# A change to a kernel

A Trainium2 kernel in raw Bass. Each change is traced through the code before it is run; then its result is given, and at the end why.

## The inputs

From the reference program:

~~~python
D_MODEL = 1024
BATCH = 1
SEQ = 256
DEPTH = 2
N_A_LAYERS = DEPTH // 2
N_B_LAYERS = DEPTH - N_A_LAYERS
CONV_WIDTH = 31
CONV_CH = D_MODEL
N_HEADS = 16
N_KV_GROUPS = 4
HEADS_PER_GROUP = N_HEADS // N_KV_GROUPS
HEAD_DIM = 64
CMP_LEN = 32
CMP_STRIDE = 16
SLC_LEN = 64
SLC_TOP_N = 16
WINDOW = 512
PHI_HIDDEN = 2 * HEAD_DIM
Q_BLOCK = 64
N_BRANCH = 3
N_EXPERTS = 16
N_EXPERT_GROUPS = 4
EXPERTS_PER_GROUP = N_EXPERTS // N_EXPERT_GROUPS
TOP_K = 2
D_EXPERT = 512
EPS = 1e-6
NEG_BIG = -1e30
kernel_name = "conv_nsa_yoco_moe_trunk"
_drawn_inputs = setup_inputs
def setup_inputs(seed: int = 0) -> dict:
    key = jax.random.key(seed)
    ks = jax.random.split(key, 32)
    nrm = jax.random.normal
    f32 = jnp.float32
    res = (2.0 * DEPTH) ** -0.5
    qg = N_HEADS * HEAD_DIM + N_BRANCH * N_HEADS
    return {
        "x": nrm(ks[0], (BATCH, SEQ, D_MODEL), f32),
        "a_norm": 1.0 + 0.01 * nrm(ks[1], (N_A_LAYERS, D_MODEL), f32),
        "a_w_in": nrm(ks[2], (N_A_LAYERS, D_MODEL, 2 * CONV_CH), f32) * D_MODEL ** -0.5,
        "a_dw": nrm(ks[3], (N_A_LAYERS, CONV_WIDTH, CONV_CH), f32) * CONV_WIDTH ** -0.5,
        "a_dw_bias": 0.01 * nrm(ks[4], (N_A_LAYERS, CONV_CH), f32),
        "a_conv_norm": 1.0 + 0.01 * nrm(ks[5], (N_A_LAYERS, CONV_CH), f32),
        "a_w_out": nrm(ks[6], (N_A_LAYERS, CONV_CH, D_MODEL), f32) * CONV_CH ** -0.5 * res,
        "kv_norm": 1.0 + 0.01 * nrm(ks[7], (D_MODEL,), f32),
        "w_kv": nrm(ks[8], (D_MODEL, 6 * N_KV_GROUPS * HEAD_DIM), f32) * D_MODEL ** -0.5,
        "cmp_pe": 0.1 * nrm(ks[9], (2, CMP_LEN, HEAD_DIM), f32),
        "phi_w1": nrm(ks[10], (2, CMP_LEN * HEAD_DIM, PHI_HIDDEN), f32) * (CMP_LEN * HEAD_DIM) ** -0.5,
        "phi_b1": 0.01 * nrm(ks[11], (2, PHI_HIDDEN), f32),
        "phi_w2": nrm(ks[12], (2, PHI_HIDDEN, HEAD_DIM), f32) * PHI_HIDDEN ** -0.5,
        "k_norm": 1.0 + 0.01 * nrm(ks[13], (N_BRANCH, HEAD_DIM), f32),
        "b_norm": 1.0 + 0.01 * nrm(ks[14], (N_B_LAYERS, D_MODEL), f32),
        "b_w_in": nrm(ks[15], (N_B_LAYERS, D_MODEL, qg), f32) * D_MODEL ** -0.5,
        "b_q_norm": 1.0 + 0.01 * nrm(ks[16], (N_B_LAYERS, HEAD_DIM), f32),
        "b_w_out": nrm(ks[17], (N_B_LAYERS, N_HEADS * HEAD_DIM, D_MODEL), f32) * (N_HEADS * HEAD_DIM) ** -0.5 * res,
        "ffn_norm": 1.0 + 0.01 * nrm(ks[18], (DEPTH, D_MODEL), f32),
        "router_w": nrm(ks[19], (D_MODEL, N_EXPERTS), f32) * D_MODEL ** -0.5,
        "router_bias": 0.01 * nrm(ks[20], (N_EXPERTS,), f32),
        "moe_w1": nrm(ks[21], (DEPTH, N_EXPERTS, D_MODEL, D_EXPERT), f32) * D_MODEL ** -0.5,
        "moe_w3": nrm(ks[22], (DEPTH, N_EXPERTS, D_MODEL, D_EXPERT), f32) * D_MODEL ** -0.5,
        "moe_w2": nrm(ks[23], (DEPTH, N_EXPERTS, D_EXPERT, D_MODEL), f32) * D_EXPERT ** -0.5 * res,
    }
def setup_inputs(seed=0):
    import zlib
    import numpy as np
    out = dict(_drawn_inputs(seed))
    spreads = {}
    factors = {'a_norm': 3.574,
     'a_conv_norm': 8.0,
     'kv_norm': 7.67,
     'cmp_pe': 2.828,
     'phi_b1': 34.76,
     'k_norm': 7.781,
     'b_norm': 8.0,
     'b_q_norm': 8.0}
    for name, (base, spread) in spreads.items():
        noise = np.random.default_rng([zlib.crc32(name.encode()), seed]).standard_normal(out[name].shape)
        drawn = base * np.exp(spread * noise) if base else spread * noise
        out[name] = __import__('jax').numpy.asarray(drawn.astype(out[name].dtype))
    for name, factor in factors.items():
        out[name] = (out[name] * factor).astype(out[name].dtype)
    return out
~~~

## The kernel

This version passes the check below. Parts that the changes do not touch are left out, as marked.

~~~python
from contextlib import ExitStack
import concourse.bass as bass
from concourse import mybir
F32 = mybir.dt.float32
F32R = mybir.dt.float32r
BF16 = mybir.dt.bfloat16
I32 = mybir.dt.int32
ALU = mybir.AluOpType
ACT = mybir.ActivationFunctionType
AX = mybir.AxisListType
P = 128
SEQ = 256
TC = SEQ // P
D = 1024
KC = D // P
TAPS = 31
HEADS, GROUPS, HPG, DH = 16, 4, 4, 64
CMP_LEN, CMP_STRIDE = 32, 16
NCMP = (SEQ - CMP_LEN) // CMP_STRIDE + 1
CPAD = 32
# ... lines 21 to 29 left out
RAWS, PARTS = 6, 3
# ... lines 31 to 53 left out
class Mem:
    def __init__(self, nc, ctx):
        def sb(name, shape, dt=F32):
            return ctx.enter_context(nc.sbuf_tensor(name, shape, dt))
        self.raw = sb("raw", [P, RAWS, CHUNK])
        self.hi = sb("hi", [P, PARTS, CHUNK], F32R)
        self.lo = sb("lo", [P, PARTS, CHUNK], F32R)
        self.arena = sb("arena", [P, ARENA])
        self.xg = [sb("xg_hi", [P, KC, P], F32R), sb("xg_lo", [P, KC, P], F32R)]
        self.gut = [sb("gut_hi", [P, 2, FC, P], F32R), sb("gut_lo", [P, 2, FC, P], F32R)]
        self.h = sb("h", [P, TC, D])
        self.hn = sb("hn", [P, TC, D])
        self.hnT = [sb("hnT_hi", [P, KC, SEQ], F32R), sb("hnT_lo", [P, KC, SEQ], F32R)]
# ... lines 67 to 69 left out
        self.before = sb("before", [P, P])
# ... lines 71 to 73 left out
        self.cmask = sb("cmask", [P, TC, CPAD])
        self.cvalid = sb("cvalid", [P, TC])
        self.cols = sb("cols", [P, KC, TAPS + 2])
        self.cols2 = sb("cols2", [P, 38])
        self.stat = sb("stat", [P, 8])
        self.rw = [sb("rw_hi", [P, KC, EXPERTS], F32R), sb("rw_lo", [P, KC, EXPERTS], F32R)]
        self.rb = sb("rb", [P, EXPERTS])
        self.wg = [sb("wg_hi", [P, KC, 3 * HEADS], F32R), sb("wg_lo", [P, KC, 3 * HEADS], F32R)]
        self.phi2 = sb("phi2", [P, 2, DH])
# ... lines 83 to 85 left out
        self.gates = sb("gates", [P, TC, 3 * HEADS])
        self.ovf = sb("ovf", [P, 2], I32)
        self.ps = ctx.enter_context(nc.psum_tensor("ps", [P, 8, BANK], F32))
    def at(self, start, *shape):
        n = 1
        for s in shape:
            n *= s
        v = self.arena[:, start:start + n]
        if len(shape) == 1:
            return v
# ... lines 96 to 101 stand in the diff
    return pe.matmul(out, x[1], w[0], start=False, stop=stop)
def both(parts, *index):
    return [p[index] for p in parts]
class Stream:
    def __init__(self, nc, M, sem, tag, off):
        self.nc, self.M, self.off = nc, M, off
        self.landed = [sem(f"{tag}_landed{i}") for i in range(RAWS)]
        self.hi, self.lo, self.used = sem(f"{tag}_hi"), sem(f"{tag}_lo"), sem(f"{tag}_used")
    def load(self, eng, n, src):
        slot = (self.off + n) % RAWS
        dst = self.M.raw[:, slot, :].rearrange("p (k f) -> p k f", k=src.shape[1])
# ... lines 113 to 117 left out
    def split_hi(self, act, j, i):
        slot = (self.off + i) % RAWS
        act.wait_ge(self.landed[slot], self.filled(j, i))
        act.wait_ge(self.used, self.number(j, i) + 1)
        self.nc.scalar.copy(self.M.hi[:, (self.off + i) % PARTS], self.M.raw[:, slot]).then_inc(self.hi, 1)
    def split_lo(self, eng, j, i):
        eng.wait_ge(self.hi, self.number(j, i) + 1)
        x = (self.off + i) % PARTS
        eng.tensor_tensor(self.M.lo[:, x], self.M.raw[:, (self.off + i) % RAWS], self.M.hi[:, x], ALU.subtract
                          ).then_inc(self.lo, 1)
    def parts(self, pe, j, i, k):
        pe.wait_ge(self.lo, self.number(j, i) + 1)
        x = (self.off + i) % PARTS
        return [t[:, x].rearrange("p (k f) -> p k f", k=k) for t in (self.M.hi, self.M.lo)]
    def wait_raw_free(self, sp, j, i):
        sp.wait_ge(self.lo, self.number(j, i) + 1)
    def wait_used(self, eng, j, i):
        eng.wait_ge(self.used, self.number(j, i) + 1 + PARTS)
# ... lines 136 to 168 left out
def norm_act(nc, act, M, s):
    for c in range(TC):
        nc.scalar.activation(M.hn[:, c, :], M.h[:, c, :], ACT.Square, accum_out=M.stat[:, c:c + 1]).then_inc(s.sq, 1)
    act.wait_ge(s.ms, 1)
    nc.scalar.activation(M.stat[:, 4:6], M.stat[:, 2:4], ACT.Sqrt).then_inc(s.sd, 1)
def norm_dve(nc, dve, M, s):
    dve.wait_ge(s.sq, TC)
    nc.vector.tensor_scalar(M.stat[:, 2:4], M.stat[:, 0:2], 1.0 / D, EPS, ALU.mult, ALU.add).then_inc(s.ms, 1)
    dve.wait_ge(s.sd, 1)
    nc.vector.reciprocal(M.stat[:, 6:8], M.stat[:, 4:6]).then_inc(s.rs, 1)
    dve.wait_ge(s.rs, 1)
    dve.wait_ge(s.gain, 16)
    for c in range(TC):
        nc.vector.scalar_tensor_tensor(M.hn[:, c, :], M.h[:, c, :], M.stat[:, 6 + c:7 + c], M.gain[:, :],
                                       ALU.mult, ALU.mult).then_inc(s.hn, 1)
# ... lines 184 to 194 left out
def bank_pair(M, b):
    return M.ps[:, b, :].rearrange("p (k t) -> p k t", k=2)
def part(x, b):
    return x[:, 2 * b:2 * b + 2, :]
def norm_evac_act(nc, act, M, s):
    for b in range(4):
        act.wait_ge(s.tp, b + 1)
        nc.scalar.copy(part(M.hnT[0], b), bank_pair(M, b)).then_inc(s.ev[0], 1)
# ... lines 203 to 209 left out
def conv_phase(nc, M, T, sem, st, nxt, gains):
# ... lines 211 to 218 left out
    chunks, ahead = conv_chunks(T), [job_chunk(T, 0, 0, i) for i in range(RAWS)]
# ... lines 220 to 229 left out
    with nc.Block() as block:
# ... lines 231 to 258 left out
        def _(pool):
# ... lines 260 to 275 left out
            for c in range(TC):
                end = c * P - (CMP_LEN - 1)
# ... lines 278 to 284 left out
        def _(act):
# ... lines 286 to 290 left out
            nc.scalar.copy(M.cols2[:], M.ps[:, 6, 0:38]).then_inc(s_cols, 1)
# ... lines 292 to 298 left out
            for c in range(KC):
# ... lines 300 to 302 left out
                nc.scalar.activation(SIG[:, c % 2], M.ps[:, 4 + c % 2, SEQ:], ACT.Sigmoid).then_inc(s_sig, 1)
# ... lines 304 to 309 left out
            nc.scalar.copy(M.rw[0][:], RW).then_inc(s_smallh, 1)
            nc.scalar.copy(M.wg[0][:], WG).then_inc(s_smallh, 1)
# ... lines 312 to 315 left out
            for c in range(KC):
                act.wait_ge(s_z, c // 4 + 1)
                nc.scalar.activation(SQ[:, c], SQ[:, c], ACT.Silu,
                                     scale=M.cols[:, c, TAPS + 1:TAPS + 2]).then_inc(s_y, 1)
                if c % 2 == 1:
                    act.wait_ge(s_y, c + 1)
                    nc.scalar.copy(M.hnT[0][:, c - 1:c + 1], SQ[:, c - 1:c + 1]).then_inc(s_yh, 1)
            st.split_hi(act, 0, NC - 1)
        @block.vector
        def _(dve):
# ... lines 326 to 330 left out
            for pair in range(KC // 2):
                for c in (2 * pair, 2 * pair + 1):
                    dve.wait_ge(s_sig, c + 1)
                    nc.vector.tensor_tensor(U[:, c, TAPS - 1:], M.ps[:, 4 + c % 2, 0:SEQ], SIG[:, c % 2],
                                            ALU.mult).then_inc(s_glu, 1)
# ... lines 336 to 349 left out
            nc.vector.tensor_scalar(RSTD[:, 0], M.ps[:, 6, 0:SEQ], 1.0 / D, EPS, ALU.mult, ALU.add).then_inc(s_ms, 1)
# ... lines 351 to 353 left out
            dve.wait_ge(s_tap, TAPS * KC)
            for half in range(2):
                cs = slice(4 * half, 4 * half + 4)
                nc.vector.tensor_tensor(SQ[:, cs], ACC[:, cs], RSTD[:, 0].unsqueeze(1).to_broadcast([P, 4, SEQ]),
                                        ALU.mult).then_inc(s_z, 1)
            dve.wait_ge(s_smallh, 2)
            nc.vector.tensor_tensor(M.rw[1][:], RW, M.rw[0][:], ALU.subtract).then_inc(s_smalll, 1)
            nc.vector.tensor_tensor(M.wg[1][:], WG, M.wg[0][:], ALU.subtract).then_inc(s_smalll, 1)
            for p in range(KC // 2):
                cs = slice(2 * p, 2 * p + 2)
                dve.wait_ge(s_yh, p + 1)
                nc.vector.tensor_tensor(M.hnT[1][:, cs], SQ[:, cs], M.hnT[0][:, cs], ALU.subtract).then_inc(s_yl, 1)
            dve.wait_ge(s_out, 1)
            for i in range(4):
                hs = M.h[:, i // 2, (i % 2) * 512:(i % 2 + 1) * 512]
                nc.vector.tensor_tensor(hs, hs, M.ps[:, i, :], ALU.add).then_inc(s_res, 1)
        @block.tensor
        def _(pe):
# ... lines 372 to 379 left out
            pe.sem_inc(st.used, PARTS)
# ... lines 381 to 414 left out
class MoeSems:
    def __init__(self, sem, tag):
        self.silu = sem(f"{tag}_silu")
        self.gu = sem(f"{tag}_gu_free")
        self.turned = sem(f"{tag}_turned_free")
# ... lines 420 to 424 left out
        self.xg = sem(f"{tag}_xg")
        self.scat, self.res = sem(f"{tag}_scatter"), sem(f"{tag}_residual")
# ... lines 427 to 429 left out
        S = M.at(4096, EGROUPS, TC, P)
# ... lines 431 to 434 left out
def route_phase(nc, M, T, sem, layer, gain, next_gain, next_landed):
# ... lines 436 to 455 left out
    CG = TC * EGROUPS
    score, biased, mb, oh1, oh2, cand = (small(x, TC, EXPERTS) for x in ("score", "biased", "mb", "oh1", "oh2", "cand"))
    hi, lo = small("hi", CG, 2), small("lo", CG, 2)
# ... lines 459 to 461 left out
    cnt, cnt2, of = small("cnt", EGROUPS), small("cnt2", EGROUPS), small("of", 2)
    with nc.Block() as block:
# ... lines 464 to 469 left out
        def _(act):
# ... lines 471 to 476 left out
            nc.scalar.copy(V.ST[:, 0:2], M.ps[:, 0, :].rearrange("p (j t) -> p j t", j=2)).then_inc(s_Ste, 1)
# ... lines 478 to 481 left out
        def _(dve):
# ... lines 483 to 485 left out
            ln = Link(dve, s_ch)
# ... lines 487 to 489 left out
            v.tensor_tensor(hi, b4[:, :, 0:2], b4[:, :, 2:4], ALU.max).then_inc(s_ch, 1)
            ln.n += 1
            ln(v.tensor_tensor(lo, b4[:, :, 0:2], b4[:, :, 2:4], ALU.min))
            v.tensor_tensor(top, hi[:, :, 0], hi[:, :, 1], ALU.max).then_inc(s_ch, 1)
            v.tensor_tensor(mn, hi[:, :, 0], hi[:, :, 1], ALU.min).then_inc(s_ch, 1)
# ... lines 495 to 539 left out
        def _(pe):
# ... lines 541 to 549 left out
            B = M.ps[:, 5, :]
# ... lines 551 to 554 left out
            pe.matmul(B[:, 8:12], M.ones[:], gm[:, 1], start=False, stop=True).then_inc(s_rk, 1)
# ... lines 556 to 566 left out
G_BANK, U_BANK, Y_BANK, T_BANK = 0, 2, 4, 6
def pe_gather(pe, M, V, j, half, s, src):
    bank = (G_BANK, U_BANK)[half]
# ... lines 570 to 576 left out
def pe_job(pe, M, V, j, s, st, src, more):
# ... lines 578 to 585 left out
    def turn(e):
# ... lines 587 to 591 left out
        mm.then_inc(s.turned, 1)
# ... lines 593 to 604 left out
    pe.wait_ge(s.xg, j * 2 + 2)
# ... lines 606 to 622 left out
def act_take_gather(nc, act, M, j, half, s):
    act.wait_ge(s.gather, j * 2 + half + 1)
    nc.scalar.copy(M.xg[0][:, 4 * half:4 * half + 4], gathered(M, half)).then_inc(s.xg_hi, 1)
def dve_take_gather(nc, dve, M, j, half, s):
    dve.wait_ge(s.xg_hi, j * 2 + half + 1)
    ks = slice(4 * half, 4 * half + 4)
    nc.vector.tensor_tensor(M.xg[1][:, ks], gathered(M, half), M.xg[0][:, ks], ALU.subtract).then_inc(s.xg, 1)
def turned(M):
    return M.ps[:, T_BANK, :].rearrange("p (k t) -> p k t", k=FC)
def act_job(nc, act, M, V, j, s, st, ydst, more):
    def take_turned(e):
        act.wait_ge(s.turned, 4 * j + e + 3)
        nc.scalar.copy(M.gut[0][:, e % 2], turned(M)).then_inc(s.gut_hi, 1)
    for i, (w, e, x) in enumerate(JOB_ORDER):
# ... lines 637 to 648 left out
        if i == JOB_CHUNKS - 1:
            st.wait_used(act, j, i)
            nc.scalar.copy(ydst(j)[:, 0:512], M.ps[:, Y_BANK, :]).then_inc(s.y_out, 1)
        if more or i + PARTS < JOB_CHUNKS:
            st.split_hi(act, j, i + PARTS)
def dve_job(nc, dve, M, V, j, s, st, gate, ydst, more):
    def take_turned(e):
        dve.wait_ge(s.gut_hi, 4 * j + e + 1)
        nc.vector.tensor_tensor(M.gut[1][:, e % 2], turned(M), M.gut[0][:, e % 2], ALU.subtract).then_inc(s.guT, 1)
    for i, (w, e, x) in enumerate(JOB_ORDER):
        if (w, x) == ("w1", 1) and e > 0:
            take_turned(e - 1)
        if (w, x) == ("w3", 1):
# ... lines 662 to 664 left out
            dve.wait_ge(s.turned, E + 1)
            nc.vector.scalar_tensor_tensor(V.GU[:, e % 2], M.ps[:, U_BANK + e % 2, :], gate(j, e), V.SIL[:, e % 2],
                                           ALU.mult, ALU.mult).then_inc(s.gu, 1)
# ... lines 668 to 681 left out
def jobs_phase(nc, M, T, sem, layer, st, nxt, ahead):
# ... lines 683 to 695 left out
        for half in range(2):
# ... lines 697 to 700 left out
        for half in range(2):
# ... lines 702 to 704 left out
    with nc.Block() as block:
# ... lines 706 to 744 left out
        def _(dve):
# ... lines 746 to 750 left out
            for i in range(4):
                dve.wait_ge(s.scat, i + 1)
                hs = M.h[:, i // 2, (i % 2) * 512:(i % 2 + 1) * 512]
                nc.vector.tensor_tensor(hs, hs, M.ps[:, i, :], ALU.add).then_inc(s.res, 1)
def overflow_phase(nc, M, T, sem, layer, st, after):
# ... lines 756 to 771 left out
    with nc.Block() as block:
# ... lines 773 to 808 left out
        def _(act):
            def body(act):
                credits(act, (s.guT, 1))
                act.wait_ge(s_St, 1)
                nc.scalar.copy(V.ST[:, 0], M.ps[:, T_BANK, 0:SEQ]).then_inc(s_prep, 1)
                nc.scalar.copy(M.jgate[:, 4], M.ps[:, 7, 0:EPG]).then_inc(s_prep, 1)
                for i in range(PARTS):
                    st.split_hi(act, 0, i)
                for half in range(2):
                    act_take_gather(nc, act, M, 0, half, s)
# ... lines 819 to 821 left out
        def _(dve):
            def body(dve):
                credits(dve, (s.gu, 2), (s.y_out, 2))
                nc.vector.tensor_scalar(M.stat[:, 0:TC], M.rank[:], float(-P), None, ALU.add).then_inc(s_ge, 1)
                dve.wait_ge(s_ge, 1)
                for c in range(TC):
                    nc.vector.tensor_scalar(V.S[:, 0, c], M.iota[:], M.stat[:, c:c + 1], None,
                                            ALU.is_equal).then_inc(s_S, 1)
                for i in range(PARTS):
                    st.split_lo(dve, 0, i)
                for half in range(2):
                    dve_take_gather(nc, dve, M, 0, half, s)
                dve.wait_ge(s_prep, 2)
                dve_job(nc, dve, M, V, 0, s, st, gate, ydst, False)
                for i in range(4):
                    dve.wait_ge(s.scat, i + 1)
                    hs = M.h[:, i // 2, (i % 2) * 512:(i % 2 + 1) * 512]
                    nc.vector.tensor_tensor(hs, hs, M.ps[:, i, :], ALU.add).then_inc(s.res, 1)
# ... lines 840 to 852 stand in the diff
    for i in range(first, end):
        st.wait_raw_free(sp, 0, i)
        k = i + RAWS
        if k < len(chunks):
            st.load(sp, k, chunks[k])
        else:
            nxt.load(sp, k - len(chunks), ahead[k - len(chunks)])
def project_phase(nc, M, T, sem, st, nxt, chunks, ahead, gain):
# ... lines 861 to 864 left out
    kv = M.at(KV, TC, 3, 512)
    q = M.at(Q, TC, 2, 512)
    dst = [(kv, b) for b in range(3)] + [(q, b) for b in range(2)]
# ... lines 868 to 871 left out
    with nc.Block() as block:
        @block.sync
        def _(sp):
            sp.dma_start(M.at(GAIN2, D), T["b_norm"][0].partition_broadcast(P)).then_inc(s_g2, 16)
            attention_loads_after(sp, st, nxt, chunks, ahead, 0, LAST_SPLIT)
        @block.scalar
        def _(act):
            norm_act(nc, act, M, n)
            for i in range(PARTS):
                st.split_hi(act, 0, i)
            norm_evac_act(nc, act, M, n)
            for i in range(KV_CHUNKS + Q_CHUNKS):
                if i % 2 == 1:
                    st.wait_used(act, 0, i)
                    x, b = dst[i // 2]
                    nc.scalar.copy(x[:, 0, b], M.ps[:, BANKS[i // 2], :]).then_inc(s_out[0], 1)
                if i == KV_CHUNKS - 1:
                    for b in range(4):
                        act.wait_ge(s_tp2, b + 1)
                        nc.scalar.copy(part(M.hnT[0], b), turn2_bank(b)).then_inc(s_ev2[0], 1)
# ... lines 892 to 896 left out
        def _(dve):
# ... lines 898 to 904 left out
            for c in range(TC):
                v.scalar_tensor_tensor(M.hn[:, c, :], M.h[:, c, :], M.stat[:, 6 + c:7 + c], M.at(GAIN2, D),
                                       ALU.mult, ALU.mult).then_inc(n.hn, 1)
# ... lines 908 to 919 left out
        def _(pe):
            pe.sem_inc(st.used, PARTS)
            norm_pe(pe, M, n)
            wait_hnT(pe, n)
            for b in range(5):
# ... lines 925 to 927 left out
                if b == 3:
                    pe.wait_ge(n.hn, 2 * TC)
                    for x in range(4):
                        for kk in range(2):
                            for c in range(TC):
                                k = 2 * x + kk
                                mm = pe.transpose(M.ps[:, TURN2 + x, kk * SEQ + c * P:kk * SEQ + (c + 1) * P],
# ... lines 935 to 937 left out
                for x in range(2):
                    w = st.parts(pe, 0, 2 * b + x, 4)
                    for c in range(TC):
                        for k in range(4):
                            mm = mm3(pe, M.ps[:, BANKS[b] + c, :],
                                     [t[:, 4 * x + k, c * P:(c + 1) * P] for t in M.hnT], [t[:, k] for t in w],
                                     x == 0 and k == 0, x == 1 and k == 3)
                    mm.then_inc(st.used, 1)
            for c in range(TC):
                for k in range(KC):
                    mm = mm3(pe, M.ps[:, GATES, c * 48:(c + 1) * 48], [t[:, k, c * P:(c + 1) * P] for t in M.hnT],
                             [t[:, k, :] for t in M.wg], k == 0, k == KC - 1)
            mm.then_inc(s_gates, 1)
def prep_phase(nc, M, T, sem, st, nxt, chunks, ahead, next_gain):
    kv = M.at(KV, TC, 6, 256)
    q = M.at(Q, TC, D)
    qn = M.hn[:].rearrange("p c (a n) -> p c a n", a=2)
    sqk, sqq = M.at(SQK, 2, TC, 256), M.at(SQQ, TC, D)
    sts = M.at(STATS, 3, 48)
    kcT = M.at(KCT, 2, 2, SEQ)
    x2 = M.at(X2, 2, GROUPS, SEQ)
    blk = M.at(BLK, 2, 16, GROUPS * NCMP)
    B60 = 16 * GROUPS * NCMP
    blk_parts = [[t[:].rearrange("p k t -> p (k t)")[:, 0:B60].rearrange("p (j n) -> p j n", j=16) for t in M.xg],
# ... lines 962 to 971 stand in the diff
             "kc_mm", "kc_sq", "kc_ms", "kc_sd", "kcn", "kcT2_mm", "vc_mm", "sq", "ssum", "std", "rstd", "kn", "qn",
             "kT", "qT_a", "qT_d", "pads", "ch", "end", "colq", "blk_hi", "blk_lo")
    S = {k: sem("p_" + k) for k in names}
    with nc.Block() as block:
        @block.sync
        def _(sp):
            sp.wait_ge(S["kcT_a"], 1)
            sp.wait_ge(S["kcT_d"], 1)
            for g2 in range(2):
                for l2 in range(2):
                    dst = x2[DH * l2:DH * (l2 + 1)].rearrange("p i (a b) t -> p i a b t", b=2)[:, :, :, g2]
                    for i in range(2):
# ... lines 984 to 997 stand in the diff
            for i in range(2):
                for a in range(2):
                    for c in range(TC):
                        mm = pe.transpose(B[:, i, a * SEQ + c * P:a * SEQ + (c + 1) * P],
                                          kv[:, c, i, a * P:(a + 1) * P], M.ident[:])
                mm.then_inc(S["kcT_mm"], 1)
            pe.wait_ge(S["kn"], 2)
            for i in range(2):
                for a in range(2):
                    for c in range(TC):
                        mm = pe.transpose(B[:, 2 + i, a * SEQ + c * P:a * SEQ + (c + 1) * P],
                                          kv[:, c, 2 + 2 * i, a * P:(a + 1) * P], M.ident[:])
                mm.then_inc(S["kn_mm"], 1)
            pe.wait_ge(S["qn"], 4)
            for b in range(4):
                for kk in range(2):
                    for c in range(TC):
                        a, r = (2 * b + kk) // HPG, (2 * b + kk) % HPG
                        mm = pe.transpose(B[:, 4 + b, kk * SEQ + c * P:kk * SEQ + (c + 1) * P],
                                          qn[:, c, a, r * P:(r + 1) * P], M.ident[:])
                mm.then_inc(S["qn_mm"], 1)
            pe.wait_ge(S["kcT_a"], 1)
            pe.wait_ge(S["kcT_d"], 1)
            for i in range(2):
                pe.wait_ge(S["blk_lo"], i + 1)
                phi = st.parts(pe, 0, first_phi + i, 16)
                for j in range(16):
                    mm = mm3(pe, B[:, i, 0:60], [t[:, j] for t in phi], [t[:, j] for t in blk_parts[i]], j == 0,
                             j == 15)
                mm.then_inc(st.used, 1)
            pe.wait_ge(S["kT"], 2)
            pe.wait_ge(S["hidk"], 1)
            pe.matmul(B[0:60, 2, 0:DH], hidk, M.phi2[:, 0], start=True, stop=True).then_inc(S["kc_mm"], 1)
            pe.wait_ge(S["hidvp"], HPG)
            for g in range(GROUPS):
                mm = pe.matmul(B[:, 3, g * DH:(g + 1) * DH], hidvp[:, g].rearrange("p r n -> p (r n)"),
                               M.phi2[:, 1], start=True, stop=True)
            mm.then_inc(S["vc_mm"], 1)
            pe.wait_ge(S["kcn"], 2)
            pe.transpose(B[:, 0, 0:60], kcn[0:60].rearrange("p a d -> p (a d)"), M.ident[0:60, 0:60]
                         ).then_inc(S["kcT2_mm"], 1)
        @block.scalar
        def _(act):
            a = nc.scalar
            act.wait_ge(S["kcT_mm"], 1)
            a.copy(kcT[:, 0], bank_pair(M, 0)).then_inc(S["kcT_a"], 1)
            for i in range(2):
                a.activation(sqk[:, i], kv[:, :, 2 + 2 * i], ACT.Square).then_inc(S["sq"], 1)
            a.activation(sqq, q, ACT.Square).then_inc(S["sq"], 1)
            act.wait_ge(S["ssum"], 1)
            a.activation(sts[:, 1], sts[:, 0], ACT.Sqrt).then_inc(S["std"], 1)
            act.wait_ge(S["kn_mm"], 1)
            act.wait_ge(S["x2_in"], 16 * 8)
            a.activation(kT[:, 0], bank_pair(M, 2), ACT.Copy, scale=M.cols2[:, 33:34]).then_inc(S["kT"], 1)
            act.wait_ge(S["colq"], 1)
# ... lines 1053 to 1063 stand in the diff
            st.wait_used(act, 0, first_phi + 1)
            a.activation(hidv.rearrange("p g n -> p (g n)"), M.ps[:, 1, 0:60], ACT.Gelu_apprx_tanh,
                         bias=M.cols2[:, 37:38]).then_inc(S["hidv"], 1)
            act.wait_ge(S["kc_mm"], 1)
            act.wait_ge(S["kn_mm"], 2)
            a.activation(kcn[0:60, 0], M.ps[0:60, 2, 0:DH], ACT.Square, accum_out=M.stat[0:60, 1:2]
                         ).then_inc(S["kc_sq"], 1)
            act.wait_ge(S["kc_ms"], 1)
            a.activation(M.stat[0:60, 3:4], M.stat[0:60, 2:3], ACT.Sqrt).then_inc(S["kc_sd"], 1)
        @block.vector
        def _(dve):
            v = nc.vector
            ln = Link(dve, S["ch"])
            dve.wait_ge(S["kcT_mm"], 2)
            v.tensor_copy(kcT[:, 1], bank_pair(M, 1)).then_inc(S["kcT_d"], 1)
            v.tensor_scalar(M.stat[:, 0:1], M.cols2[:, 35:36], DH ** -0.5, None, ALU.mult).then_inc(S["colq"], 1)
            dve.wait_ge(S["sq"], 3)
            ln(v.tensor_reduce(sts[:, 0, 0:16], sqk.rearrange("p i c (g d) -> p (i c g) d", d=DH), AX.X, ALU.add))
            ln(v.tensor_reduce(sts[:, 0, 16:48], sqq.rearrange("p c (h d) -> p (c h) d", d=DH), AX.X, ALU.add))
            v.tensor_scalar(sts[:, 0], sts[:, 0], 1.0 / DH, EPS, ALU.mult, ALU.add).then_inc(S["ssum"], 1)
            dve.wait_ge(S["std"], 1)
            ln(v.reciprocal(sts[:, 2], sts[:, 1]))
            for i in range(2):
                r = sts[:, 2, 8 * i:8 * i + 8].rearrange("p (c g) -> p c g", c=TC)
                k_i = kv[:, :, 2 + 2 * i].rearrange("p c (g d) -> p c g d", d=DH)
                v.tensor_tensor(k_i, k_i,
                                r.unsqueeze(3).to_broadcast([P, TC, GROUPS, DH]), ALU.mult).then_inc(S["kn"], 1)
            for c in range(TC):
                for pr in range(2):
                    r = sts[:, 2, 16 + 16 * c + 8 * pr:24 + 16 * c + 8 * pr].rearrange("p (g r) -> p g r", g=2)
                    v.tensor_tensor(qn[:, c, pr].rearrange("p (r g d) -> p g r d", g=2, d=DH),
                                    q[:, c, pr * 512:(pr + 1) * 512].rearrange("p (g r d) -> p g r d", g=2, d=DH),
                                    r.unsqueeze(3).to_broadcast([P, 2, HPG, DH]), ALU.mult).then_inc(S["qn"], 1)
            dve.wait_ge(S["qn"], 4)
            dve.wait_ge(S["x2_in"], 16 * 8)
            for i in range(2):
                for hj in range(2):
                    win = x2[:, i, :, 16 * hj:16 * hj + 240].rearrange("p g (n j x) -> p j g n x", j=8, x=2)
                    for g in range(GROUPS):
                        pe_col = M.cols2[:, 16 * i + 8 * hj:16 * i + 8 * hj + 8]
                        o = v.tensor_tensor(blk[:, i, 8 * hj:8 * hj + 8, g * NCMP:(g + 1) * NCMP], win[:, :, g, :, 0],
                                            pe_col.unsqueeze(2).to_broadcast([P, 8, NCMP]), ALU.add)
                    o.then_inc(S["blk"], 1)
            for i in range(2):
                dve.wait_ge(S["blk_hi"], i + 1)
# ... lines 1109 to 1121 stand in the diff
            dve.wait_ge(S["kc_sq"], 1)
            v.tensor_scalar(M.stat[0:60, 2:3], M.stat[0:60, 1:2], 1.0 / DH, EPS, ALU.mult, ALU.add
                            ).then_inc(S["kc_ms"], 1)
            dve.wait_ge(S["kc_sd"], 1)
            ln(v.reciprocal(M.stat[0:60, 4:5], M.stat[0:60, 3:4]))
            for x in range(2):
                v.tensor_scalar(kcn[0:60, x], M.ps[0:60, 2, 0:DH], M.stat[0:60, 4:5], None, ALU.mult
                                ).then_inc(S["kcn"], 1)
            dve.wait_ge(S["vc_mm"], 1)
            for r in range(HPG):
                rs = slice(CPAD * r, CPAD * (r + 1))
                v.tensor_copy(vcbd[rs, :, r], M.ps[rs, 3, 0:256].rearrange("p (g d) -> p g d", d=DH)
# ... lines 1134 to 1178 stand in the diff
                g, pair, half, a = where(h)
                nk = P * (c + 1)
# ... lines 1181 to 1188 stand in the diff
                c = n // HEADS
                pe.wait_ge(S["scaled"], 2 * (n + 1))
                if n >= 2:
                    pe.wait_ge(S["pt"], n - 1)
                else:
                    pe.wait_ge(S["c_ch"], 4)
                if n > COMPRESSED:
                    pe.wait_ge(S["c_ev"], TC)
                for kc in range(c + 1):
                    for b in range(2):
                        x = 2 * kc + b
                        mm = pe.transpose(B[:, TURN + n % 2, x * P:(x + 1) * P],
                                          pb[:, n % 3, b, kc * P:(kc + 1) * P], M.ident[:])
                mm.then_inc(S["t_mm"], 1)
# ... lines 1203 to 1213 stand in the diff
                    scores(n)
                if 2 <= n < N + 2:
                    turn(n - 2)
                if n >= 3:
                    values(n - 3)
                if n == COMPRESSED + 2:
                    pe.wait_ge(S["c_p"], TC)
                    pe.wait_ge(S["pt"], COMPRESSED + 1)
                    for c in range(TC):
                        for g in range(GROUPS):
                            mm = pe.transpose(B[:, TURN + c, g * P:(g + 1) * P], sc[:, c, g * HPG:(g + 1) * HPG
                                              ].rearrange("p r n -> p (r n)"), M.ident[:])
                        mm.then_inc(S["c_tp"], 1)
            for c in range(TC):
                for g in range(GROUPS):
                    mm = pe.matmul(B[:, 2 * c + g // 2, (g % 2) * 256:(g % 2 + 1) * 256], ptc[:, c, g], vcbd[:, g],
                                   start=False, stop=(g % 2 == 1), skip_group_check=True)
            mm.then_inc(S["pv"], 1)
            pe.wait_ge(S["o_ev"], 4)
            for b in range(4):
                turn_pe(pe, M, b, o).then_inc(S["o_tp"], 1)
            pe.wait_ge(S["oT_d"], 4)
            for p in range(KC // 2):
                mm = out_chunk(pe, M, oT, st.parts(pe, 0, W0 + p, 2), p, 4)
                mm.then_inc(st.used if p < KC // 2 - 1 else S["out"], 1)
# ... lines 1239 to 1244 stand in the diff
                    act.wait_ge(S["max"], n + 1)
                    if n >= 3:
                        act.wait_ge(S["t_mm"], n - 2)
                    for b in range(2):
                        a.activation(pb[:, n % 3, b, 0:nk], M.ps[:, SCORE + n % 2, b * SEQ:b * SEQ + nk], ACT.Exp,
                                     bias=nm[:, n, b:b + 1], accum_out=sm[:, n, b:b + 1]).then_inc(S["exp"], 1)
                if n == 4:
                    act.wait_ge(S["c_ch"], 7)
                    for c in range(TC):
                        a.activation(sc[:, c], sc[:, c], ACT.Exp).then_inc(S["c_exp"], 1)
                if n >= 2:
                    m = n - 2
                    blocks = 2 * (m // HEADS + 1)
# ... lines 1258 to 1265 stand in the diff
                        a.copy(ptc[:, c], M.ps[:, TURN + c, :].rearrange("p (g q) -> p g q", g=GROUPS)
                               ).then_inc(S["c_ev"], 1)
            act.wait_ge(S["pv"], N + 1)
            for c in range(TC):
                a.copy(o[:, c, 0:512], M.ps[:, 2 * c, :]).then_inc(S["o_ev"], 1)
# ... lines 1271 to 1277 stand in the diff
            ln = Link(dve, S["c_ch"])
            ch2 = Link(dve, S["sm_ch"])
            scf = sc.rearrange("p c h n -> p (c h) n")
            def highest(n):
                nk = P * (n // HEADS + 1)
                dve.wait_ge(S["s_mm"], n + 1)
                v.tensor_reduce(nm[:, n], M.ps[:, SCORE + n % 2, :].rearrange("p (b k) -> p b k", b=2)[:, :, 0:nk],
                                AX.X, ALU.max, negate=True).then_inc(S["max"], 1)
            def scale(n):
                c, h = n // HEADS, n % HEADS
                nk = P * (c + 1)
                dve.wait_ge(S["exp"], 2 * (n + 1))
                ch2(v.reciprocal(gr[:, n], sm[:, n]))
                ch2(v.tensor_tensor(gr[:, n], gr[:, n], M.gates[:, c, 3 * h + 1:3 * h + 3], ALU.mult))
                for b in range(2):
                    v.tensor_scalar(pb[:, n % 3, b, 0:nk], pb[:, n % 3, b, 0:nk], gr[:, n, b:b + 1], None, ALU.mult
                                    ).then_inc(S["scaled"], 1)
            def compressed_scores():
                for c in range(TC):
                    dve.wait_ge(S["c_mm"], c + 1)
                    for g2 in range(2):
                        ln(v.tensor_tensor(sc[:, c].rearrange("p (a b r) n -> p b a r n", a=2, b=2)[:, g2],
                                           M.ps[:, TURN + c, :].rearrange("p (a r b n) -> p b a r n", a=2, r=HPG, b=2
                                                                          )[:, g2],
                                           M.cmask[:, c].unsqueeze(1).unsqueeze(1).to_broadcast([P, 2, HPG, CPAD]),
                                           ALU.add))
            def compressed_gates():
                ch2(v.reciprocal(cst[:, 2], cst[:, 1]))
                for c in range(TC):
                    cs = slice(16 * c, 16 * c + 16)
                    g0 = M.gates[:, c].rearrange("p (h b) -> p h b", b=3)[:, :, 0]
                    ch2(v.scalar_tensor_tensor(cst[:, 3, cs], cst[:, 2, cs], M.cvalid[:, c:c + 1], g0, ALU.mult,
# ... lines 1310 to 1317 stand in the diff
                if n == 2:
                    ln(v.tensor_reduce(cst[:, 0], scf, AX.X, ALU.max, negate=True))
                if n == 3:
                    for c in range(TC):
                        ln(v.tensor_tensor(sc[:, c], sc[:, c], cst[:, 0, 16 * c:16 * c + 16].unsqueeze(2
                           ).to_broadcast([P, HEADS, CPAD]), ALU.add))
                if n == 5:
                    dve.wait_ge(S["c_exp"], TC)
# ... lines 1326 to 1332 stand in the diff
            for b in range(4):
# ... lines 1334 to 1340 stand in the diff
                v.tensor_tensor(hs, hs, M.ps[:, 4 + i, :], ALU.add).then_inc(S["wl"], 1)
def build(nc, T, out):
    with ExitStack() as ctx:
        sem = Sems(nc, ctx)
        M = Mem(nc, ctx)
        s_conv = Stream(nc, M, sem, "wconv", 0)
# ... lines 1347 to 1362 left out
        def load_again(sp):
            for i in range(RAWS):
                dst = M.raw[:, i, :].rearrange("p (k f) -> p k f", k=att[i].shape[1])
# ... lines 1366 to 1400 left out
~~~

## The check

Each version is built for the chip and then run in the instruction-level simulator with its race detector on. The run must end, and the outputs must be finite and agree with the reference within bounds. A version can fail by a data race, a semaphore race, a deadlock, NaN or inf, wrong values, a read of memory that it has not written, or a refusal by the build. The simulator fills memory that was never written with NaN and refuses most reads of bytes that still belong to an earlier tile.

## Change 1, to the kernel above

~~~diff
--- before.py
+++ after.py
@@ -96,6 +96,9 @@
         names = "abcd"[:len(shape)]
         return v.rearrange(f"p ({' '.join(names)}) -> p {' '.join(names)}",
                            **{k: s for k, s in zip(names, shape)})
+    def spare(self, start, *shape):
+        n = shape[0] * shape[1]
+        return [t[:, PARTS - 1, start:start + n].rearrange("p (a b) -> p a b", a=shape[0]) for t in (self.hi, self.lo)]
 def mm3(pe, out, x, w, start, stop):
     pe.matmul(out, x[0], w[0], start=start, stop=False)
     pe.matmul(out, x[0], w[1], start=False, stop=False)
@@ -840,13 +843,14 @@
             when(dve, body)
 KV = 0
 KCT = KT = 3072
-QT = SQQ = 4096
+SQQ = 4096
 Q = BLK = SC = 6144
 PTC = 7168
-X2 = GAIN2 = PTB = 8192
+X2 = GAIN2 = 8192
 VCBD = SQK = 10240
-KCMPT, HIDK, HIDV, HIDVP, KCN, STATS = 11264, 11392, 11456, 11520, 12032, 12160
+HIDK, HIDV, HIDVP, KCN, STATS = 11392, 11456, 11520, 12032, 12160
 CST, SMALL = HIDK, STATS
+PTB, KCMPT = 0, 1024
 KV_CHUNKS, Q_CHUNKS, PHI_CHUNKS = 6, 4, 2
 LAST_SPLIT = KV_CHUNKS + Q_CHUNKS + PARTS
 def attention_loads_after(sp, st, nxt, chunks, ahead, first, end):
@@ -962,10 +966,10 @@
                  [t[:].rearrange("p a k t -> p (a k t)")[:, 0:B60].rearrange("p (j n) -> p j n", j=16)
                   for t in M.gut]]
     kT = M.at(KT, 2, 2, SEQ)
-    qT = M.at(QT, KC, SEQ)
+    qT = M.hnT
     hidk, hidv = M.at(HIDK, 60), M.at(HIDV, GROUPS, NCMP)
     hidvp = M.at(HIDVP, GROUPS, HPG, CPAD)
-    kcn, kcmpT = M.at(KCN, 2, DH), M.at(KCMPT, GROUPS, CPAD)
+    kcn, kcmpT = M.at(KCN, 2, DH), M.spare(KCMPT, GROUPS, CPAD)
     vcbd = M.at(VCBD, GROUPS, HPG, DH)
     first_phi = KV_CHUNKS + Q_CHUNKS
     names = ("kcT_mm", "kn_mm", "qn_mm", "kcT_a", "kcT_d", "x2_in", "blk", "hid_mm", "hidk", "hidv", "hidvp",
@@ -984,14 +988,16 @@
                         sp.dma_start(dst[:, i, :, 0:SEQ - l2], kcT[DH * g2:DH * (g2 + 1), i, :, l2:SEQ]
                                      ).then_inc(S["x2_in"], 16)
             sp.dma_start(M.gain[:], T["ffn_norm"][1].partition_broadcast(P)).then_inc(next_gain, 16)
-            attention_loads_after(sp, st, nxt, chunks, ahead, LAST_SPLIT, LAST_SPLIT + PHI_CHUNKS)
+            attention_loads_after(sp, st, nxt, chunks, ahead, LAST_SPLIT, LAST_SPLIT + 1)
             sp.wait_ge(S["x2_in"], 16 * 8)
         @block.gpsimd
         def _(pool):
             nc.gpsimd.memset(M.at(HIDVP, 512), 0.0).then_inc(S["pads"], 1)
-            nc.gpsimd.memset(M.at(KCMPT, 128), 0.0).then_inc(S["pads"], 1)
             pool.wait_ge(S["ssum"], 1)
             nc.gpsimd.memset(M.at(VCBD, 1024), 0.0).then_inc(S["pads"], 1)
+            st.wait_used(pool, 0, first_phi + 1)
+            for t in kcmpT:
+                nc.gpsimd.memset(t.bitcast(F32), 0.0).then_inc(S["pads"], 1)
         @block.tensor
         def _(pe):
             B = M.ps
@@ -1053,11 +1059,11 @@
             for i in range(2):
                 act.wait_ge(S["blk"], 2 * (i + 1))
                 a.copy(blk_parts[i][0], blk[:, i]).then_inc(S["blk_hi"], 1)
-            for b in (0, 2):
+            for b in range(4):
                 act.wait_ge(S["qn_mm"], b + 1)
-                a.activation(part(qT, b), bank_pair(M, 4 + b), ACT.Copy, scale=M.stat[:, 0:1]
+                a.activation(part(qT[0], b), bank_pair(M, 4 + b), ACT.Copy, scale=M.stat[:, 0:1]
                              ).then_inc(S["qT_a"], 1)
-            for i in range(LAST_SPLIT, LAST_SPLIT + PHI_CHUNKS):
+            for i in range(LAST_SPLIT, LAST_SPLIT + 1):
                 st.split_hi(act, 0, i)
             st.wait_used(act, 0, first_phi)
             a.activation(hidk, M.ps[:, 0, 0:60], ACT.Gelu_apprx_tanh, bias=M.cols2[:, 36:37]).then_inc(S["hidk"], 1)
@@ -1109,13 +1115,13 @@
                 v.tensor_tensor(blk_parts[i][1], blk[:, i], blk_parts[i][0], ALU.subtract).then_inc(S["blk_lo"], 1)
             dve.wait_ge(S["kn_mm"], 2)
             v.tensor_scalar(kT[:, 1], bank_pair(M, 3), M.cols2[:, 34:35], None, ALU.mult).then_inc(S["kT"], 1)
-            for b in (1, 3):
-                dve.wait_ge(S["qn_mm"], b + 1)
-                v.tensor_scalar(part(qT, b), bank_pair(M, 4 + b), M.stat[:, 0:1], None, ALU.mult
-                                ).then_inc(S["qT_d"], 1)
-            for i in range(LAST_SPLIT, LAST_SPLIT + PHI_CHUNKS):
+            for b in range(4):
+                dve.wait_ge(S["qT_a"], b + 1)
+                v.scalar_tensor_tensor(part(qT[1], b), bank_pair(M, 4 + b), M.stat[:, 0:1], part(qT[0], b), ALU.mult,
+                                       ALU.subtract).then_inc(S["qT_d"], 1)
+            for i in range(LAST_SPLIT, LAST_SPLIT + 1):
                 st.split_lo(dve, 0, i)
-            dve.wait_ge(S["pads"], 3)
+            dve.wait_ge(S["pads"], 2)
             dve.wait_ge(S["hidv"], 1)
             for r in range(HPG):
                 v.tensor_copy(hidvp[:, :, r, 0:NCMP], hidv).then_inc(S["hidvp"], 1)
@@ -1134,45 +1140,55 @@
                               ).then_inc(S["end"], 1)
             dve.wait_ge(S["kcT2_mm"], 1)
             for g2 in range(2):
+                if g2 == 0:
+                    dve.wait_ge(S["pads"], 4)
                 hs = slice(DH * g2, DH * (g2 + 1))
-                v.tensor_scalar(kcmpT[hs].rearrange("p (a b) n -> p a b n", b=2)[:, :, g2, 0:NCMP],
-                                M.ps[hs, 0, 0:60].rearrange("p (a b n) -> p a b n", a=2, b=2)[:, :, g2],
-                                M.cols2[hs, 32:33], None, ALU.mult).then_inc(S["end"], 1)
+                hi, lo = (t[hs].rearrange("p (a b) n -> p a b n", b=2)[:, :, g2, 0:NCMP] for t in kcmpT)
+                turned = M.ps[hs, 0, 0:60].rearrange("p (a b n) -> p a b n", a=2, b=2)[:, :, g2]
+                ln(v.tensor_scalar(hi, turned, M.cols2[hs, 32:33], None, ALU.mult))
+                v.scalar_tensor_tensor(lo, turned, M.cols2[hs, 32:33], hi, ALU.mult, ALU.subtract
+                                       ).then_inc(S["end"], 1)
 def attend_phase(nc, M, T, sem, st, nxt, chunks, ahead):
     kv = M.at(KV, TC, 6, 256)
-    qT, kT = M.at(QT, KC, SEQ), M.at(KT, 2, 2, SEQ)
-    kcmpT, vcbd = M.at(KCMPT, GROUPS, CPAD), M.at(VCBD, GROUPS, HPG * DH)
+    qT, kT = M.hnT, M.at(KT, 2, 2, SEQ)
+    kTp = [t[:].rearrange("p k t -> p (k t)").rearrange("p (b a k) -> p b a k", b=2, a=2) for t in M.xg]
+    vp = [t[:].rearrange("p a k t -> p (a k t)").rearrange("p (c b n) -> p c b n", c=TC, b=2) for t in M.gut]
+    kcmpT, vcbd = M.spare(KCMPT, GROUPS, CPAD), M.at(VCBD, GROUPS, HPG * DH)
     sc = M.at(SC, TC, HEADS, CPAD)
     ptc = M.at(PTC, TC, GROUPS, P)
     hnf = M.hn[:].rearrange("p c d -> p (c d)")
     pb = hnf[:, 0:1536].rearrange("p (n b k) -> p n b k", n=3, b=2)
-    ptb = M.at(PTB, 2, 4, P)
+    ptb = [t.rearrange("p a (x q) -> p a x q", q=P) for t in M.spare(PTB, 2, 4 * P)]
     o, oT = M.hn, M.hnT
     cst = M.at(CST, 8, 32)
     nm, sm, gr = (M.at(SMALL + 64 * i, 32, 2) for i in range(3))
     N = TC * HEADS
     names = ("c_mm", "c_ch", "c_exp", "c_p", "c_tp", "c_ev", "s_mm", "max", "exp", "scaled", "t_mm", "pt", "pv",
-             "o_ev", "o_tp", "oT_a", "oT_d", "out", "res", "sm_ch", "wl")
+             "o_ev", "o_tp", "oT_a", "oT_d", "out", "res", "sm_ch", "wl", "kv_hi",
+             "kv_lo", "pt_hi")
     S = {k: sem("a_" + k) for k in names}
     W0 = KV_CHUNKS + Q_CHUNKS + PHI_CHUNKS
     SCORE, TURN = 4, 6
     COMPRESSED = 6
+    def turned_bank(n):
+        blocks = 2 * (n // HEADS + 1)
+        return M.ps[:, TURN + n % 2, 0:blocks * P].rearrange("p (x q) -> p x q", q=P)
     def where(h):
         g, r = h // HPG, h % HPG
         return g, (g // 2) * HPG + r, slice(DH * (g % 2), DH * (g % 2) + DH), g // 2
     with nc.Block() as block:
         @block.sync
         def _(sp):
-            attention_loads_after(sp, st, nxt, chunks, ahead, LAST_SPLIT + PHI_CHUNKS, len(chunks))
+            attention_loads_after(sp, st, nxt, chunks, ahead, LAST_SPLIT + 1, len(chunks))
         @block.tensor
         def _(pe):
             B = M.ps
             for c in range(TC):
                 for pair in range(KC):
                     a = pair // HPG
-                    mm = pe.matmul(B[:, TURN + c, pair * 2 * CPAD:(pair + 1) * 2 * CPAD],
-                                   qT[:, pair, c * P:(c + 1) * P],
-                                   kcmpT[:, 2 * a:2 * a + 2].rearrange("p g n -> p (g n)"), start=True, stop=True)
+                    mm = mm3(pe, B[:, TURN + c, pair * 2 * CPAD:(pair + 1) * 2 * CPAD],
+                             [t[:, pair, c * P:(c + 1) * P] for t in qT],
+                             [t[:, 2 * a:2 * a + 2].rearrange("p g n -> p (g n)") for t in kcmpT], True, True)
                 mm.then_inc(S["c_mm"], 1)
             def scores(n):
                 c, h = n // HEADS, n % HEADS
@@ -1181,8 +1197,10 @@
                 if n >= 2:
                     pe.wait_ge(S["exp"], 2 * (n - 1))
                 bank = B[:, SCORE + n % 2, :].rearrange("p (b k) -> p b k", b=2)
-                pe.matmul(bank[:, :, 0:nk], qT[half, pair, c * P:(c + 1) * P], kT[half, :, a, 0:nk], start=True,
-                          stop=False)
+                if n == 0:
+                    pe.wait_ge(S["kv_lo"], 1)
+                mm3(pe, bank[:, :, 0:nk], [t[half, pair, c * P:(c + 1) * P] for t in qT],
+                    [t[half, :, a, 0:nk] for t in kTp], True, False)
                 pe.matmul(bank[:, :, nk - P:nk], M.identb[:], M.causal[:].unsqueeze(1).to_broadcast([P, 2, P]),
                           start=False, stop=True).then_inc(S["s_mm"], 1)
             def turn(n):
@@ -1203,11 +1221,16 @@
             def values(n):
                 c, h = n // HEADS, n % HEADS
                 pe.wait_ge(S["pt"], n + 1)
+                if n == 0:
+                    pe.wait_ge(S["kv_lo"], 2)
                 for kc in range(c + 1):
                     for b in range(2):
-                        mm = pe.matmul(B[:, 2 * c + h // 8, (h % 8) * DH:(h % 8 + 1) * DH], ptb[:, n % 2, 2 * kc + b],
-                                       kv[:, kc, 3 + 2 * b, (h // HPG) * DH:(h // HPG + 1) * DH],
-                                       start=(h % 8 == 0 and kc == 0 and b == 0), stop=False, skip_group_check=True)
+                        for i, (x, y) in enumerate(((0, 0), (0, 1), (1, 0))):
+                            mm = pe.matmul(B[:, 2 * c + h // 8, (h % 8) * DH:(h % 8 + 1) * DH],
+                                           ptb[x][:, n % 2, 2 * kc + b],
+                                           vp[y][:, kc, b, (h // HPG) * DH:(h // HPG + 1) * DH],
+                                           start=(h % 8 == 0 and kc == 0 and b == 0 and i == 0), stop=False,
+                                           skip_group_check=True)
                 mm.then_inc(S["pv"], 1)
             for n in range(N + 3):
                 if n < N:
@@ -1239,6 +1262,8 @@
         @block.scalar
         def _(act):
             a = nc.scalar
+            a.copy(kTp[0], kT).then_inc(S["kv_hi"], 1)
+            a.copy(vp[0], kv[:, :, 3:6:2]).then_inc(S["kv_hi"], 1)
             for n in range(N + 2):
                 if n < N:
                     nk = P * (n // HEADS + 1)
@@ -1258,8 +1283,7 @@
                     act.wait_ge(S["t_mm"], m + 1)
                     if m >= 2:
                         act.wait_ge(S["pv"], m - 1)
-                    a.copy(ptb[:, m % 2, 0:blocks], M.ps[:, TURN + m % 2, 0:blocks * P].rearrange(
-                        "p (x q) -> p x q", q=P)).then_inc(S["pt"], 1)
+                    a.copy(ptb[0][:, m % 2, 0:blocks], turned_bank(m)).then_inc(S["pt_hi"], 1)
                 if n == COMPRESSED + 2:
                     for c in range(TC):
                         act.wait_ge(S["c_tp"], c + 1)
@@ -1271,7 +1295,8 @@
             for b in range(4):
                 act.wait_ge(S["o_tp"], b + 1)
                 a.copy(part(oT[0], b), bank_pair(M, b)).then_inc(S["oT_a"], 1)
-            st.split_hi(act, 0, len(chunks) - 1)
+            for i in range(LAST_SPLIT + 1, len(chunks)):
+                st.split_hi(act, 0, i)
         @block.vector
         def _(dve):
             v = nc.vector
@@ -1310,8 +1335,19 @@
                                                ALU.mult))
                     v.tensor_tensor(sc[:, c], sc[:, c], cst[:, 3, cs].unsqueeze(2).to_broadcast([P, HEADS, CPAD]),
                                     ALU.mult).then_inc(S["c_p"], 1)
+            def turned_lo(n):
+                dve.wait_ge(S["pt_hi"], n + 1)
+                blocks = 2 * (n // HEADS + 1)
+                v.tensor_tensor(ptb[1][:, n % 2, 0:blocks], turned_bank(n), ptb[0][:, n % 2, 0:blocks], ALU.subtract
+                                ).then_inc(S["pt"], 1)
+            dve.wait_ge(S["kv_hi"], 1)
+            v.tensor_tensor(kTp[1], kT, kTp[0], ALU.subtract).then_inc(S["kv_lo"], 1)
+            dve.wait_ge(S["kv_hi"], 2)
+            v.tensor_tensor(vp[1], kv[:, :, 3:6:2], vp[0], ALU.subtract).then_inc(S["kv_lo"], 1)
             compressed_scores()
             for n in range(N):
+                if n >= 3:
+                    turned_lo(n - 3)
                 highest(n)
                 if n >= 1:
                     scale(n - 1)
@@ -1326,7 +1362,10 @@
                     ch2(v.tensor_reduce(cst[:, 1], scf, AX.X, ALU.add))
                 if n == 6:
                     compressed_gates()
+            turned_lo(N - 3)
             scale(N - 1)
+            for n in range(N - 2, N):
+                turned_lo(n)
             dve.wait_ge(S["pv"], N + 1)
             for c in range(TC):
                 v.tensor_copy(o[:, c, 512:1024], M.ps[:, 2 * c + 1, :]).then_inc(S["o_ev"], 1)
@@ -1334,7 +1373,8 @@
                 dve.wait_ge(S["oT_a"], b + 1)
                 v.tensor_tensor(part(oT[1], b), bank_pair(M, b), part(oT[0], b), ALU.subtract
                                 ).then_inc(S["oT_d"], 1)
-            st.split_lo(dve, 0, len(chunks) - 1)
+            for i in range(LAST_SPLIT + 1, len(chunks)):
+                st.split_lo(dve, 0, i)
             dve.wait_ge(S["out"], 1)
             for i in range(4):
                 hs = M.h[:, i // 2, (i % 2) * 512:(i % 2 + 1) * 512]
~~~

### Trace

1. The hunks in order.
- `Mem.spare` views slot PARTS-1 = 2 of `hi` and `lo` (F32R).
- Constants: QT goes, PTB = 0 and KCMPT = 1024 become offsets in the spare slot.
- prep: `qT = M.hnT`, `kcmpT` is a hi/lo pair, the loads and splits end at LAST_SPLIT + 1, and the pool clears `kcmpT` late.
- ACT writes four qT hi pairs; DVE writes four lo pairs; the DVE pads waits become 2 and 4; `kcmpT` is written as hi and lo.
- attend: `kTp` on `xg`, `vp` on `gut`, `ptb` on the spare slot, new semaphores kv_hi, kv_lo, pt_hi, matmuls tripled, `turned_lo` on DVE, splits 14 and 15 at the end.

2. Does the spare slot belong to nobody in that time? KV 6 + Q 4 + PHI 2 + four output chunks make 16; LAST_SPLIT = 13. `load_again` fills `M.raw[:, i, :]` with `att[i]`, so chunk i uses raw slot i and the offset is a multiple of 6 (its assignment is left out). Part slots are then i % 3: chunk 10 in 1, 11 in 2, 12 in 0, 13 in 1, 14 in 2, 15 in 0. Slot 2 is idle from the last read of 11 to the split of 14, which is the split moved into attend.

3. First writer of the spare: pool, after `st.wait_used(pool, 0, first_phi + 1)`, used >= 11 + 1 + 3 = 15. PE seeds 3 and adds one per chunk, so 15 means chunks 0 to 11 are done, phi's second included. Then both memsets reach pads 3 and 4. DVE writes `hi` only after `dve.wait_ge(S["pads"], 4)`, so the zero padding cannot land over the values.

4. Could pads >= 2 be met by the wrong memset? HIDVP gives 1, VCBD 2, kcmpT 3 and 4, all on pool, and the last two stand behind a wait. The Trainium skill's GPSIMD page has each Q7 take its share of each instruction in turn, and an instruction complete only when all eight cores are done, so a later one does not complete first. Closed. Does DVE waiting for 4 form a cycle? Pool needs phi on PE; phi needs blk_lo, which DVE gives long before. No.

5. Sizes: ptb takes 2 × 512 = 1024 elements from 0, kcmpT 128 from 1024, to 1152. A phi chunk is 16 × 128 = 2048 per partition, so the slot is large enough. `xg` holds 8 × 128 = 1024 = 2·2·256; `gut` holds 2·4·128 = 1024 = TC·2·256. `kv[:, :, 3:6:2]` selects 3 and 5, equal to the old `3 + 2 * b`.

6. qT in hnT. Last readers of hnT are the gate matmuls in the preceding block. ACT writes bank pairs 4 to 7 with scale stat 0 after colq; DVE reads the same bank only after `qT_a` b + 1, so no two engines meet in a bank, and stat 0 is ordered through colq. lo = psum·scale − hi, the right sign. One PSUM tensor input per instruction: legal. In attend, `oT` is the same hnT; ACT writes it after o_tp, and PE issued those transposes after every score matmul, with matmuls completing in program order. Closed.

7. kcmpT values: hi has shape [64, 2, 15], `turned` the same from bank 0, and `ln` waits between hi and lo. The `end` count stays. The memset goes through `bitcast(F32)`, while PE reads F32R; a rule of the builder against that is not in the printed material, and zeros are the same in both forms.

8. prep's splits: split_hi 13 waits used >= 14, i.e. chunk 10 consumed. ACT has issued blk_hi and qT before that, and PE waits for blk_lo, which follows blk_hi. SP waits lo >= 14, which split_lo 13 gives. Attend loads 14 and 15 wait lo 15 and 16, given at the end. No lost load.

9. Tripled matmuls. Compressed: start True on the first of three per pair clears bits in the whole bank, but earlier pairs are complete and data stays. Scores: start on the first, then the causal matmul with stop. Values: start only for h % 8 == 0, kc = b = i = 0; the next head's columns have clear bits, so its first matmul overwrites and the others add. The vcbd matmuls still accumulate with start False.

10. kv_hi and kv_lo: ACT copies kT and v first; DVE subtracts after 1 and 2; PE waits kv_lo 1 at scores(0) and 2 at values(0). The lo subtractions come before `compressed_scores`, needing only ACT, so no cycle.

11. Loop by hand. PE trip n: scores(n), turn(n-2), values(n-3). ACT: exp(n), hi copy n-2. DVE: turned_lo(n-3), highest(n), scale(n-1).
- n = 3: DVE waits pt_hi 1, from ACT trip 2, which needs max 3 (given) and t_mm 1; PE turn(0) needs scaled 2 from DVE trip 1 and c_ch 4. Goes on; values(0) then gets pt 1.
- General n: pt_hi n-2 needs turn(n-3) in PE trip n-1, needing scaled 2(n-2) from DVE trip n-2 and pt n-4 from the same trip. scores(n) lies behind values(n-4), pt n-3, from DVE trip n-1. All earlier.

12. Trip 8: PE does turn(6) and values(5), then waits pt 7. turned_lo(6) stands first in DVE trip 9, before highest(9) which would need scores(9). It needs pt_hi 7 from ACT trip 8, before that trip's c_tp wait; max 9 needs scores(8), already issued. pt 7 arrives, and banks 6 and 7 are free of both readers before c_tp is written. turn(7) waits c_ev 2.

13. Tail: turned_lo(29) needs turn(29) in PE trip 31, scaled 60 from DVE trip 30. scale(31) follows, then turned_lo(30) needs scaled 62 from trip 31 and turned_lo(31) needs scaled 64, just given. Had scale(31) been after turned_lo(31), this would stop; it is not. pv reaches 33 = N + 1.

14. Buffer reuse: ACT writes ptb hi slot m % 2 after pv >= m-1, i.e. values(m-2) done, which itself waited for DVE's lo by pt. DVE's lo write follows pt_hi of that copy, so the same pv covers it. DVE reads the turn bank after ACT's copy; turn(m+2) waits pt m+1. No collision.

15. End: split_hi 14 overwrites spare hi after ACT saw pv 33 and o_tp 4; split_lo 14 follows DVE's pv 33. Split 15 waits used 16, chunk 12, which PE reaches after oT_d 4, already given by DVE. No cycle.

16. Weighing: no fault met. The riskiest new access is ptb and kcmpT in part slot 2, closed by `st.wait_used(pool, 0, first_phi + 1)` at one end and `act.wait_ge(S["pv"], N + 1)` at the other. What remains open is a builder rule on the F32 memset of bytes read as F32R. The forecast is a pass.

Verdict before the run: it passes the check (chance of passing: 83 in 100).

### Result

The version passed the check.

## Why change 1 passed

A near version was refused by the build:

~~~text
AssertionError: memset: ap has dtype dt.float32r, which MEMSET cannot write (the compiler back end fails NEFF generation with NCC_IXCG864, an ISA check); memset a float32 bitcast of the access pattern instead, ap.bitcast(dt.float32), which fills it with the constant's float32 bits (a float32r matmul truncates the low 12 mantissa bits of whatever the tile holds)
  line 1404, in build: phase(prep_phase, s_att, s_moe1, att, moe1_first, gains[3])
  line 1389, in phase: f(nc, M, T, own, *args)
  line 991, in prep_phase: @block.gpsimd
  line 996, in _: nc.gpsimd.memset(M.at(KCMPT, 2 * P).bitcast(F32R), 0.0).then_inc(S["pads"], 1)
~~~

From that version to this one (the hunks that bear on the fault; 9 others are left out):

~~~diff
--- before.py
+++ after.py
@@ -97,6 +97,7 @@
         return v.rearrange(f"p ({' '.join(names)}) -> p {' '.join(names)}",
                            **{k: s for k, s in zip(names, shape)})
-    def parts_at(self, hi, lo, *shape):
-        return [self.at(x, *shape).bitcast(F32R) for x in (hi, lo)]
+    def spare(self, start, *shape):
+        n = shape[0] * shape[1]
+        return [t[:, PARTS - 1, start:start + n].rearrange("p (a b) -> p a b", a=shape[0]) for t in (self.hi, self.lo)]
 def mm3(pe, out, x, w, start, stop):
     pe.matmul(out, x[0], w[0], start=start, stop=False)
@@ -968,5 +970,5 @@
     hidk, hidv = M.at(HIDK, 60), M.at(HIDV, GROUPS, NCMP)
     hidvp = M.at(HIDVP, GROUPS, HPG, CPAD)
-    kcn, kcmpT = M.at(KCN, 2, DH), M.parts_at(KCMPT, KCMPT + P, GROUPS, CPAD)
+    kcn, kcmpT = M.at(KCN, 2, DH), M.spare(KCMPT, GROUPS, CPAD)
     vcbd = M.at(VCBD, GROUPS, HPG, DH)
     first_phi = KV_CHUNKS + Q_CHUNKS
@@ -994,5 +996,7 @@
             pool.wait_ge(S["ssum"], 1)
             nc.gpsimd.memset(M.at(VCBD, 1024), 0.0).then_inc(S["pads"], 1)
-            nc.gpsimd.memset(M.at(KCMPT, 2 * P).bitcast(F32R), 0.0).then_inc(S["pads"], 1)
+            st.wait_used(pool, 0, first_phi + 1)
+            for t in kcmpT:
+                nc.gpsimd.memset(t.bitcast(F32), 0.0).then_inc(S["pads"], 1)
         @block.tensor
         def _(pe):
@@ -1137,4 +1141,6 @@
             dve.wait_ge(S["kcT2_mm"], 1)
             for g2 in range(2):
+                if g2 == 0:
+                    dve.wait_ge(S["pads"], 4)
                 hs = slice(DH * g2, DH * (g2 + 1))
                 hi, lo = (t[hs].rearrange("p (a b) n -> p a b n", b=2)[:, :, g2, 0:NCMP] for t in kcmpT)
@@ -1340,9 +1347,9 @@
             compressed_scores()
             for n in range(N):
+                if n >= 3:
+                    turned_lo(n - 3)
                 highest(n)
                 if n >= 1:
                     scale(n - 1)
-                if n >= 3:
-                    turned_lo(n - 3)
                 if n == 2:
                     ln(v.tensor_reduce(cst[:, 0], scf, AX.X, ALU.max, negate=True))
~~~

The easiest place to break is the clearing of the `kcmpT` padding, because both halves are now views of `hi` and `lo`, declared `F32R`. The rule is in the build's message: MEMSET cannot write `dt.float32r`, and a float32 bitcast of the access pattern must be cleared instead. The near version wrote `nc.gpsimd.memset(M.at(KCMPT, 2 * P).bitcast(F32R), 0.0)`, turning float32 arena bytes into the refused dtype. This version writes `nc.gpsimd.memset(t.bitcast(F32), 0.0)` for each `t` in `kcmpT`, the form the message asks for.

The slot is free when cleared: `st.wait_used(pool, 0, first_phi + 1)` asks for 11 + 1 + 3 = 15, which covers the second phi chunk. `dve.wait_ge(S["pads"], 4)` keeps the zeros ahead of the values.

A second trap lies in the loop order. In trip 8 PE waits for `COMPRESSED + 1` = 7 on `pt` before it can issue scores(9). The near version called `highest(n)` before `turned_lo(n - 3)`. By the code, its trip 9 would wait on scores(9) while holding back turned_lo(6), the seventh `pt`: a deadlock, not run, since the build stopped first. Here `turned_lo(n - 3)` stands ahead of `highest(n)`.

On a chip. No chip run of this version is shown, and a pass in the simulator leaves that open.

The trace in hindsight. The forecast was right. Steps 3, 7 and 12 decided it. Step 6 has one wrong word: ACT reads bank pairs 4 to 7 and writes `qT[0]`, so it does not write those banks; its conclusion holds. Recounted: `used` 15 for the spare slot, `pt` 7 in trip 8, `scaled` 60 for turn(29), and `pv` 33 at the end all hold. Step 7 left the F32 memset open; the near version's message settles it, since that bitcast is what the builder demands. Step 12 found the order that the near version lacks. Among the steps resting on left-out lines: 2 (the stream's offset, inferred from `load_again`), 3, 8 and 15 (the body of `number`), and 7 (`Link`, taken to wait between hi and lo). The pass agrees with those readings in the simulator.

To carry over. When a buffer moves into float32r storage, check that each memset on it goes through a float32 bitcast. When a semaphore's last increment moves to another engine, trace the trip where a one-off wait asks for it.
